# A change to a kernel

A Trainium2 kernel in raw Bass. Each change is traced through the code before it is run; then its result is given, and at the end why.

## The inputs

From the reference program:

~~~python
D_MODEL = 1024
BATCH = 1
SEQ = 256
DEPTH = 2
GRID_W = 64
CTX_LEN = 256
EPS = 1e-6
N_MOD = 9
DN_HEADS = 4
DN_HEAD_DIM = 128
DN_WIDTH = DN_HEADS * DN_HEAD_DIM
CONV_WIDTH = 3
DN_CHUNK = 64
DIFF_HEADS = 4
DIFF_QK_DIM = 64
DIFF_V_DIM = 2 * DIFF_QK_DIM
DIFF_WIDTH = DIFF_HEADS * DIFF_V_DIM
Q_BLOCK = 128
ROPE_BASE = 10000.0
RET_HEADS = 8
RET_KEY_DIM = D_MODEL // RET_HEADS
RET_VALUE_DIM = 2 * RET_KEY_DIM
RET_V_WIDTH = RET_HEADS * RET_VALUE_DIM
RET_CHUNK = 64
D_FF = 2816
N_AB_LAYERS = (DEPTH + 1) // 2
N_RET_LAYERS = DEPTH // 2
AB_SIZES = [DN_WIDTH] * 4 + [2 * DN_HEADS] * 2 + [DIFF_WIDTH] * 3
AB_IN = sum(AB_SIZES)
RET_SIZES = [RET_HEADS * RET_KEY_DIM] * 2 + [RET_V_WIDTH] * 2
RET_IN = sum(RET_SIZES)
kernel_name = "hybrid_deltanet_diffattn_retention_macaron_dit"
F32 = jnp.float32
~~~

The reference program's inputs, by name, type and shape:

~~~text
x: float32 [1, 256, 1024]
c: float32 [1, 1024]
ctx: float32 [1, 256, 1024]
c_ctx: float32 [1024]
ada_w: float32 [2, 1024, 9216]
ada_b: float32 [2, 9216]
norm_w: float32 [2, 3, 1024]
final_norm_w: float32 [1024]
ffn_w_in: float32 [2, 2, 1024, 5632]
ffn_w_out: float32 [2, 2, 2816, 1024]
ab_w_in: float32 [1, 1024, 3600]
ab_conv_w: float32 [1, 3, 1536]
dn_A_log: float32 [1, 2, 4]
dn_dt_bias: float32 [1, 2, 4]
dn_norm_w: float32 [1, 128]
diff_lambda: float32 [1, 4, 64]
diff_subln_w: float32 [1, 128]
ab_w_out: float32 [1, 1024, 1024]
ret_w_in: float32 [1, 1024, 6144]
ret_decay_logit: float32 [1, 2, 8]
ret_w_out: float32 [1, 2048, 1024]
~~~

## The kernel

This version passes the check below. Parts that the changes do not touch are left out, as marked.

~~~python
import math
import numpy as np
import concourse.bass as bass
from concourse import mybir
F32 = mybir.dt.float32
F32R = mybir.dt.float32r
BF16 = mybir.dt.bfloat16
ALU = mybir.AluOpType
ACT = mybir.ActivationFunctionType
AX = mybir.AxisListType
P = 128
D = 1024
KD = D // P
SEQ = 256
T = 2 * SEQ
NT = T // P
# ... lines 17 to 23 left out
CTX, LAT = slice(0, SEQ), slice(SEQ, T)
NEG = -1.0e30
LEVELS = 7
C_ID, C_ONE, C_TRIF, C_TRIB, C_CUTF, C_CUTB, C_ROTD, C_ROTR = range(8)
C_COSD, C_SIND = 8 * P, 8 * P + SEQ
NCONST = 8 * P + 2 * SEQ
def constants():
# ... lines 31 to 46 left out
    inv = f32(10000.0) ** (-np.arange(0, axis, 2, dtype=f32) / f32(axis))
# ... lines 48 to 68 left out
class Tally:
    def __init__(self, sem):
        self.sem, self.n, self.i, self.k = sem, 0, 0, 0
    def inc(self, instruction, by=1):
        instruction.then_inc(self.sem, by)
        self.n += by
    def now(self):
        return self.n + self.i * self.k
    def enter(self, i, k):
        self.i, self.k, self.at = i, k, self.n
    def wait_by(self, eng):
        eng.wait_ge(self.sem, self.now())
    def leave(self, rounds):
        assert self.n - self.at == self.k, (self.n, self.at, self.k)
        self.n = self.at + rounds * self.k
# ... lines 84 to 86 left out
def build(nc, a):
    sems = {}
    def sem(name):
        if name not in sems:
            sems[name] = nc.alloc_semaphore(name)
        return sems[name]
# ... lines 93 to 95 left out
    def put(name, shape, dt=F32, at=None):
        size = int(np.prod(shape[1:])) * (2 if dt == BF16 else 4)
        if at is None:
            at = cursor[0]
            cursor[0] += (size + 31) // 32 * 32
            assert cursor[0] <= end, (name, cursor[0], end)
        return nc.alloc_sbuf_tensor_at(name, shape, dt, offset=at), at
    x, _ = put("x", [P, KD, T])
    h_hi, at_h = put("h_hi", [P, KD, T], F32R)
    h_lo, _ = put("h_lo", [P, KD, T], F32R)
    w_raw = [put(f"w_raw{i}", [P, 2048])[0] for i in range(2)]
    w_hi, w_lo = [None, None], [None, None]
    w_hi[0], at_ring = put("w_hi0", [P, 2048], F32R)
    w_lo[0], _ = put("w_lo0", [P, 2048], F32R)
    w_hi[1], _ = put("w_hi1", [P, 2048], F32R)
# ... lines 111 to 117 stand in the diff
    prod, at_prod = put("prod", [P, 2, T])
    const, _ = put("const", [P, NCONST])
    mcol, _ = put("mcol", [P, 2, NADA])
    mbias, _ = put("mbias", [P, NADA])
    norm_g, _ = put("norm_g", [P, 7, KD])
    mod, _ = put("mod", [P, 6, 3, 2, KD])
    mod_tmp, _ = put("mod_tmp", [P, 2, KD])
    conv_w, _ = put("conv_w", [P, 12, 3])
    vecs, _ = put("vecs", [P, 8])
    gate_in, _ = put("gate_in", [P, 2, 32])
    small, _ = put("small", [P, 512])
    hid_hi, _ = put("hid_hi", [P, FA, T], F32R, at=at_r)
    hid_lo, _ = put("hid_lo", [P, FA, T], F32R, at=at_r + FA * T * 4)
    ada0, _ = put("ada0", [P, KD, D], at=at_r)
    c_cols = small[:, 440:440 + 2 * KD]
    KB = 1024
    dn, _ = put("dn", [P, 4, DNH, T], at=at_r)
    df, _ = put("df", [P, 3 * DFH, T], at=at_r + 32 * KB)
    df_v, _ = put("df_v", [P, NT, DFH, P], at=at_r + 56 * KB)
    df_o, _ = put("df_o", [P, NT, DFH, P], at=at_r + 64 * KB)
    k_tok, _ = put("k_tok", [P, NT, DNH, P], at=at_r + 32 * KB)
    v_tok, _ = put("v_tok", [P, NT, DNH, P], at=at_r + 40 * KB)
    dn_sq, _ = put("dn_sq", [P, 2, DNH, T], at=at_r + 48 * KB)
    gram_t, delta_t, sys_t, cut_t, inv_n, inv_t, xbuf, v_new, state, k_stage = ([None, None] for _ in range(10))
    spots = [at_r + 48 * KB + 2 * KB * i for i in range(8)] + [at_h + 2 * KB * i for i in range(12)]
    for d in range(2):
        for buf, name in ((delta_t, "decay_t"), (gram_t, "qk_t"), (sys_t, "sys_t"), (cut_t, "cut_t"),
                          (inv_n, "inv"), (inv_t, "inv_t"), (xbuf, "xbuf"), (v_new, "v_new"),
                          (state, "state"), (k_stage, "k_stage")):
            buf[d], _ = put(f"{name}{d}", [P, DNH, P], at=spots.pop(0))
    levels, _ = put("levels", [P, 2 * LEVELS * P], at=at_r + 64 * KB)
    dn_o, _ = put("dn_o", [P, NT, DNH, P], at=at_r + 16 * KB)
    y_dn, _ = put("y_dn", [P, DNH, T], at=at_r)
    o_sq, _ = put("o_sq", [P, NT * DNH, P], at=at_r + 8 * KB)
    df_sq, _ = put("df_sq", [P, NT * DFH, P], at=at_r)
    y_df, _ = put("y_df", [P, DFH, T], at=at_h + 24 * KB)
    rq, _ = put("rq", [P, RH, SEQ], at=at_r)
    rk, _ = put("rk", [P, RH, T], at=at_r + 8 * KB)
    rv, _ = put("rv", [P, NT, 2 * D], at=at_r + 24 * KB)
    rg, _ = put("rg", [P, 16, SEQ], at=at_r + 56 * KB)
    ry_hi, _ = put("ry_hi", [P, 16, SEQ], F32R, at=at_r + 56 * KB)
    ry_lo, _ = put("ry_lo", [P, 16, SEQ], F32R, at=at_r + 8 * KB)
    rc, _ = put("rc", [P, 12 * SEQ], at=at_ada)
    r_decay = [put(f"r_decay{i}", [P, 4 * SEQ], at=at_h + 4 * KB * i)[0] for i in range(2)]
    r_back = [put(f"r_back{i}", [P, 4 * SEQ], at=at_h + (8 + 4 * i) * KB)[0] for i in range(2)]
    r_probs = [put(f"r_probs{i}", [P, 4 * SEQ], at=at_h + (16 + 4 * i) * KB)[0] for i in range(2)]
    r_kst = [put(f"r_kst{i}", [P, T], at=at_h + (24 + 2 * i) * KB)[0] for i in range(2)]
    r_square, _ = put("r_square", [P, 2 * SEQ], at=at_h + 28 * KB)
    ps = nc.alloc_psum_tensor("ps", [P, 8, 512], F32)
    NRM = 4
    def c_(i):
        return const[:, i * P:(i + 1) * P]
    ident, ones = c_(C_ID), c_(C_ONE)
# ... lines 171 to 187 left out
    def tiles(key, t0):
        return lambda r: a[key][bass.ds(t0 + r, 1)].rearrange("a p n -> (a p) n")
    ffn_runs(0)
    run("diff", 6, 2048, tiles("w_ab", 0))
    run("ab", 1, D, lambda r: a["w_ab16"])
    run("conv", 6, 2048, tiles("w_ab", 6))
    run("z", 2, 2048, tiles("w_ab", 12))
    run("about", KD, D, tiles("w_ab_out", 0))
# ... lines 196 to 207 left out
        _, s0, n, _, _ = R[name]
# ... lines 209 to 230 left out
    acc_free = sem("acc_free")
    silu_done = sem("silu_done")
    hidden_hi = sem("hidden_hi")
    hidden_lo = sem("hidden_lo")
# ... lines 235 to 241 stand in the diff
    shifted = sem("shifted")
    h_hi_done = sem("h_hi_done")
    h_lo_done = sem("h_lo_done")
    ada_ready = [sem(f"ada_ready{i}") for i in range(2)]
    ada_dot = sem("ada_dot")
    loaded = sem("loaded")
    c_silu = sem("c_silu")
    norms = ["n00", "n01", "n02", "n10", "n11", "n12", "fin"]
    chunks_before = {n: KD * i for i, n in enumerate(norms)}
# ... lines 251 to 257 left out
    ADA_SHIFT = KD
    ADA_START = 2 * KD
    c_loaded, x_loaded = sem("c_loaded"), sem("x_loaded")
    ada0_ready, ada0_done = [sem(f"ada0_ready{k}") for k in range(KD)], sem("ada0_done")
    def sp_program(sp):
# ... lines 263 to 269 left out
        for dst, key in ((mbias[:], "mbias"), (norm_g[:], "norm_g"), (conv_w[:], "conv_w"),
                         (vecs[:, 0:1], "dn_norm"), (vecs[:, 1:2], "subln")):
# ... lines 272 to 274 left out
        sp.dma_start(small[:, 0:16], a["ret_decay"][0, :].partition_broadcast(P)).then_inc(loaded, 16)
        sp.dma_start(small[:, 64:320], a["lam"][0, :].partition_broadcast(P)).then_inc(loaded, 16)
# ... lines 277 to 296 left out
        sp.dma_start(a["out"], x[:, :, LAT]).then_inc(sem("out_stored"), 16)
        sp.wait_ge(sem("out_stored"), 16)
    ADA_BEFORE_DN = ADA_START + 60 + 2
    def pool_program(pool):
        def tile(t, slot, wait=True):
            if wait:
                pool.wait_ge(ada_dot, 2 * t - 2)
            index = t if isinstance(t, int) and t < ADA_SHIFT else t - ADA_START + ADA_SHIFT
# ... lines 305 to 308 left out
        for t in range(2):
            pool.wait_ge(ada_dot, 2 * (ADA_SHIFT - 1 + t))
            tile(ADA_START + t, t, wait=False)
        with pool.Fori(0, (ADA_BEFORE_DN - ADA_START - 2) // 2) as i:
            for b in range(2):
                tile(ADA_START + 2 + 2 * i + b, b)
# ... lines 315 to 320 left out
    def split_hi(act, s, slot, elems, deferred=False):
        act.wait_ge(raw_ready[slot], 8 * (s - slot) + 16)
        if not (isinstance(s, int) and s < 2):
            act.wait_ge(step_done, s - 1)
        act.activation(w_hi[slot][:, 0:elems], w_raw[slot][:, 0:elems], ACT.Copy).then_inc(hi_ready, 1)
    def act_up(act, name, cols):
        u0 = ups_before[name]
        n = cols.stop - cols.start
        def body(s, slot, r, ahead):
            act.wait_ge(step_done, s + 1)
            act.activation(sil[:, slot, 0:n], ps[:, 2 * slot, cols], ACT.Silu).then_inc(silu_done, 1)
            if ahead:
                split_hi(act, s + 2, slot, ahead)
            act.wait_ge(acc_free, s + 3)
            act.activation(hid_hi[:, bass.ds(r, 1), cols].rearrange("p a n -> p (a n)"), prod[:, slot, 0:n],
# ... lines 336 to 342 left out
    def act_square(act, norm, r, slot, cols):
        n = cols.stop - cols.start
        if not (isinstance(r, int) and chunks_before[norm] + r < 2):
            act.wait_ge(ssq_done, chunks_before[norm] + r - 1)
        act.activation(prod[:, slot, 0:n], x[:, bass.ds(r, 1), cols].rearrange("p a n -> p (a n)"),
                       ACT.Square).then_inc(sq_ready, 1)
    warm_root, _ = put("warm_root", [P, 1])
    warmed = sem("warmed")
    def act_down_norm(act, name, norm, cols):
        s0 = R[name][1]
        def body(s, slot, r, ahead):
            if ahead:
                split_hi(act, s + 2, slot, ahead)
            if isinstance(r, int) and r == KD - 1:
                act.activation(warm_root[:], vecs[:, 2:3], ACT.Sqrt).then_inc(warmed, 1)
# ... lines 358 to 367 stand in the diff
        def one(c, b):
            act.wait_ge(normed, base_c + c + 1)
            if not (isinstance(c, int) and base_c + c < 2):
                act.wait_ge(h_lo_done, base_c + c - 1)
            for st, cols in live(norm):
                last = act.activation(sil[:, b, cols], prod[:, b, cols], ACT.Identity,
                                      bias=mod[:, k, 1, st, bass.ds(c, 1)], scale=mod[:, k, 0, st, bass.ds(c, 1)])
            last.then_inc(shifted, 1)
            act.wait_ge(shifted, base_c + c + 1)
            cols = streams_of(norm)
            act.activation(h_hi[:, bass.ds(c, 1), cols].rearrange("p a n -> p (a n)"), sil[:, b, cols],
# ... lines 379 to 384 left out
    def streams_of(norm):
        return slice(live(norm)[0][1].start, T)
    def live(norm):
        return ((1, LAT),) if norm in ("n12", "fin") else ((0, CTX), (1, LAT))
    ALL = slice(0, T)
    def scalar_program(act):
        act.wait_ge(c_loaded, 48)
        act.activation(c_cols, c_cols, ACT.Silu).then_inc(c_silu, 1)
        act.activation(silu_c[:], silu_c[:], ACT.Silu).then_inc(c_silu, 1)
        act.wait_ge(sem("eps_set"), 1)
        act.wait_ge(x_loaded, 32)
        for r in range(KD):
            act_square(act, "n00", r, r % 2, ALL)
        act_root(act, "n00", 0, 1.0 / D)
# ... lines 399 to 401 left out
        act_modulate(act, "n00")
# ... lines 403 to 405 left out
        act_down_norm(act, "down0b", "n01", ALL)
        act_root(act, "n01", 0, 1.0 / D)
        act_modulate(act, "n01")
        act_ab(act)
        act_down_norm(act, "about", "n02", ALL)
        act_root(act, "n02", 0, 1.0 / D)
        act_modulate(act, "n02")
# ... lines 413 to 415 left out
        act_down_norm(act, "down1b", "n10", ALL)
# ... lines 417 to 426 left out
        act_root(act, "n12", 2, 1.0 / D)
        act_modulate(act, "n12")
        act_up(act, "up3a", LAT)
        act_plain(act, "down3a")
        act_up(act, "up3b", LAT)
        act_down_norm(act, "down3b", "fin", LAT)
        act_root(act, "fin", 2, 1.0 / D)
    order_v = Tally(sem("vector_order"))
# ... lines 435 to 438 left out
    def ada_tile(dve, t, slot):
        dve.wait_ge(ada_ready[slot], 8 * ((t if isinstance(t, int) and t < ADA_SHIFT else t - ADA_START + ADA_SHIFT) - slot) + 16)
        for st in range(2):
            if not (isinstance(t, int) and t == 0 and st == 0):
                dve.wait_ge(ada_dot, 2 * t + st)
            dve.scalar_tensor_tensor(out=ada_product[:], in0=ada_w[:, slot, :], scalar=1.0, in1=silu_c[:, st, :],
                                     op0=ALU.mult, op1=ALU.mult, accum_out=mcol[:, st, bass.ds(t, 1)]) \
               .then_inc(ada_dot, 1)
    ada_next = [0]
    def dve_up(dve, name, cols, ada):
        u0, t0 = ups_before[name], ada_next[0]
        n = cols.stop - cols.start
        def body(s, slot, r, ahead):
            dve.wait_ge(silu_done, u0 + r + 1)
            if not (isinstance(r, int) and u0 + r < 2):
                dve.wait_ge(hidden_lo, u0 + r - 1)
            dve.tensor_tensor(prod[:, slot, 0:n], sil[:, slot, 0:n], ps[:, 2 * slot + 1, cols], ALU.mult) \
               .then_inc(acc_free, 1)
# ... lines 457 to 459 left out
            dve.tensor_tensor(hid_lo[:, bass.ds(r, 1), cols].rearrange("p a n -> p (a n)"), prod[:, slot, 0:n],
                              hid_hi[:, bass.ds(r, 1), cols].rearrange("p a n -> p (a n)").bitcast(F32),
                              ALU.subtract).then_inc(hidden_lo, 1)
            for q in range(ada):
                ada_tile(dve, t0 + ada * r + q, (t0 + q) % 2)
        walk(dve, name, body, skip=2)
        ada_next[0] += ada * R[name][2]
    def dve_down(dve, name, norm_gate, streams, ada):
        k, t0 = norms.index(norm_gate), ada_next[0]
        def body(s, slot, r, ahead):
            dve.wait_ge(step_done, s + 1)
            for st, cols in streams:
                xc = x[:, bass.ds(r, 1), cols].rearrange("p a n -> p (a n)")
                last = dve.scalar_tensor_tensor(out=xc, in0=ps[:, 2 * slot, cols],
                                                scalar=mod[:, k, 2, st, bass.ds(r, 1)], in1=xc,
                                                op0=ALU.mult, op1=ALU.add)
# ... lines 476 to 485 stand in the diff
        def bias(m):
            return over(mbias[:, t + m * KD:t + (m + 1) * KD], 2)
        dve.wait_ge(ada_dot, 2 * (t + 3 * KD)) if norm != "n00" else None
        order_v.inc(dve.tensor_tensor(mod_tmp[:], mcol[:, :, t + KD:t + 2 * KD], bias(1), ALU.add))
        order_v.wait_by(dve)
        order_v.inc(dve.scalar_tensor_tensor(out=mod[:, k, 0], in0=mod_tmp[:], scalar=1.0,
                                             in1=over(norm_g[:, k, :], 2), op0=ALU.add, op1=ALU.mult))
        dve.tensor_tensor(mod[:, k, 1], mcol[:, :, t:t + KD], bias(0), ALU.add).then_inc(mod_ready, 1)
        order_v.wait_by(dve)
    def dve_gate(dve, norm):
        k = norms.index(norm)
        t = 3 * KD * k + 2 * KD
        dve.wait_ge(ada_dot, 2 * (t + KD))
        order_v.inc(dve.tensor_tensor(mod_tmp[:], mcol[:, :, t:t + KD], over(mbias[:, t:t + KD], 2), ALU.add))
        order_v.wait_by(dve)
# ... lines 501 to 516 stand in the diff
        dve.wait_ge(mod_ready, norms.index(norm) + 1)
        def flat(ap, c):
            return ap[:, bass.ds(c, 1), cols].rearrange("p a n -> p (a n)")
# ... lines 520 to 526 stand in the diff
               .then_inc(h_lo_done, 1)
        normalise(0, 0)
        normalise(1, 1)
        with dve.Fori(0, (KD - 2) // 2) as i:
# ... lines 531 to 536 left out
    BOTH = ((0, CTX), (1, LAT))
    ONLY = ((1, LAT),)
    def vector_program(dve):
        dve.memset(vecs[:, 2:3], EPS).then_inc(sem("eps_set"), 1)
        for slot in range(2):
            dve.memset(sil[:, slot], 0.0).then_inc(acc_free, 1)
        dve.wait_ge(c_silu, 2)
        for t in range(ADA_SHIFT):
            ada_tile(dve, t, t % 2)
        dve.wait_ge(x_loaded, 32)
        dve_rstd(dve, "n00", 0)
# ... lines 548 to 550 left out
        order_v.inc(dve.tensor_scalar(vecs[:, 1:2], vecs[:, 1:2], 1.0 - LAMBDA_INIT, None, ALU.mult))
        dve.wait_ge(ada0_done, 1)
        dve.tensor_copy(mcol[:, :, ADA_SHIFT:ADA_START],
                        ps[:, 5, 0:2 * KD].rearrange("p (n s) -> p s n", s=2)).then_inc(ada_dot, 2 * KD)
        ada_next[0] = ADA_START
        dve.wait_ge(ada_dot, 2 * ADA_START)
        dve_mod(dve, "n00")
        dve_modulate(dve, "n00")
        dve_up(dve, "up0a", ALL, 2)
# ... lines 560 to 569 stand in the diff
        dve_mod(dve, "n02")
        dve_rstd(dve, "n02", 0)
        dve_modulate(dve, "n02")
        dve_gate(dve, "n02")
# ... lines 574 to 583 stand in the diff
        dve_up(dve, "up2b", ALL, 0)
        dve_down(dve, "down2b", "n10", BOTH, 0)
        dve_mod(dve, "n11")
        dve_rstd(dve, "n11", 0)
        dve_modulate(dve, "n11")
        dve_ret(dve)
        dve_gate(dve, "n11")
        dve_down(dve, "retout", "n11", ONLY, 0)
        dve_mod(dve, "n12")
        dve_rstd(dve, "n12", 2)
        dve_modulate(dve, "n12")
        dve_gate(dve, "n12")
        dve_up(dve, "up3a", LAT, 0)
        dve_down(dve, "down3a", "n12", ONLY, 0)
        dve_up(dve, "up3b", LAT, 0)
        dve_down(dve, "down3b", "n12", ONLY, 0)
        dve_rstd(dve, "fin", 2)
# ... lines 601 to 607 stand in the diff
            hi = w_hi[slot][:, off + k * P:off + (k + 1) * P]
            lo = w_lo[slot][:, off + k * P:off + (k + 1) * P]
            pe.matmul(out, lo, rhs_hi(k), start=first and k == 0, stop=False)
            pe.matmul(out, hi, rhs_lo(k), start=False, stop=False)
            mm = pe.matmul(out, hi, rhs_hi(k), start=False, stop=last and k == nk - 1)
        return mm
    def pe_ready(pe, s):
        pe.wait_ge(lo_ready, s + 1)
        pe.wait_ge(acc_free, s + 1)
    def pair_products(pe, s, slot, cols, norm=None):
        pe_ready(pe, s)
        for k in range(KD if norm else 0):
            pe.wait_ge(h_lo_done, chunks_before[norm] + k + 1)
            for u in range(2):
                mm = products(pe, ps[:, 2 * slot + u, cols], slot, u * D + k * P, 1, lambda _: h_hi[:, k, cols],
                              lambda _: h_lo[:, k, cols], k == 0, k == KD - 1)
        for u in range(0 if norm else 2):
            mm = products(pe, ps[:, 2 * slot + u, cols], slot, u * D, KD,
                          lambda k: h_hi[:, k, cols], lambda k: h_lo[:, k, cols])
        mm.then_inc(step_done, 1)
    def pe_pairs(pe, name, cols, norm=None):
        def body(s, slot, r, ahead):
            pair_products(pe, s, slot, cols, norm if isinstance(r, int) and r == 0 else None)
# ... lines 631 to 641 stand in the diff
        def body(s, slot, r, ahead):
            pe_ready(pe, s)
            if up and isinstance(r, int) and r == 0:
                pe.wait_ge(hidden_lo, up - 1)
            off = s
            for k in range(nk):
                if up and isinstance(r, int) and r == 0 and k == nk - 1:
                    pe.wait_ge(hidden_lo, up)
                if ready and isinstance(r, int) and r == 0:
# ... lines 651 to 655 left out
                mm = pe.matmul(ps[:, 2 * slot, cols], whi, hi(k), start=False, stop=k == nk - 1)
            mm.then_inc(step_done, 1)
            if norm and not (isinstance(r, int) and r == 0):
                pe_ssq(pe, norm, r - 1, 1 - slot, t0)
# ... lines 660 to 668 stand in the diff
            pe_pairs(pe, name, cols, norm=of if part == "a" else None)
            pe_down(pe, f"down{j}{part}", nf, lambda k: hid_hi[:, k, cols], lambda k: hid_lo[:, k, cols], cols,
                    norm=norm if part == "b" else None, up=ups_before[name] + nf, t0=t0)
    def tensor_program(pe):
        pe.wait_ge(x_loaded, 32)
        for r in range(KD):
            pe_ssq(pe, "n00", r, r % 2, 0)
        pe.wait_ge(c_silu, 1)
        for k in range(KD):
            pe.wait_ge(ada0_ready[k], 16)
            for n in range(KD):
                mm = pe.matmul(ps[:, 5, 2 * n:2 * n + 2], ada0[:, k, n * P:(n + 1) * P],
# ... lines 681 to 703 stand in the diff
    ab_turned, ab_placed = sem("ab_turned"), sem("ab_placed")
    gates, _ = put("gates", [P, 12, 32])
    ab_tok, G_Y, G_ABS, G_EXP, G_S, G_S2, G_POLY, G_OUT = (gates[:, n, :] for n in range(8))
    log_decay, beta, g_tmp = gates[:, 8, :], gates[:, 9, :], gates[:, 10, :]
    ab_raw, _ = put("ab_raw", [P, NT, 16])
    qk_inv = small[:, 460:492].rearrange("p (w t h) -> p w t h", w=2, t=NT)
    qk_root = small[:, 16:48].rearrange("p (w t h) -> p w t h", w=2, t=NT)
    dsm, _ = put("dsm", [P, 2, 6, 4])
    la_stage, _ = put("la_stage", [P, 2, 4])
    attn_s, _ = put("attn_s", [P, 6])
    attn_n, _ = put("attn_n", [P, 2, 12])
    at_probs = [put(f"at_probs{i}", [P, 2, T], at=at_r + 4 * KB * i)[0] for i in range(2)]
    at_mixed = [put(f"at_mixed{i}", [P, T], at=at_r + (8 + 2 * i) * KB)[0] for i in range(2)]
    at_turned = [put(f"at_turned{i}", [P, T], at=at_r + (12 + 2 * i) * KB)[0] for i in range(2)]
    abs_ready, exp_ready = sem("abs_ready"), sem("exp_ready")
    def dve_softplus(dve, y, out, n, use):
        ab, ex, s, s2, p = (g[:, 0:n] for g in (G_ABS, G_EXP, G_S, G_S2, G_POLY))
        order_v.inc(dve.tensor_scalar(ab, y, -1.0, None, ALU.mult))
        order_v.wait_by(dve)
        dve.tensor_tensor(ab, ab, y, ALU.max).then_inc(abs_ready, 1)
        dve.wait_ge(exp_ready, use)
        order_v.inc(dve.tensor_scalar(s, ex, 2.0, None, ALU.add))
        order_v.wait_by(dve)
        order_v.inc(dve.reciprocal(s2, s))
        order_v.wait_by(dve)
        order_v.inc(dve.tensor_tensor(s, ex, s2, ALU.mult))
        order_v.wait_by(dve)
        order_v.inc(dve.tensor_tensor(s2, s, s, ALU.mult))
        order_v.wait_by(dve)
        order_v.inc(dve.tensor_scalar(p, s2, 1.0 / 17.0, None, ALU.mult))
        for term in range(7, 0, -1):
            order_v.wait_by(dve)
            order_v.inc(dve.scalar_tensor_tensor(out=p, in0=p, scalar=1.0 / (2 * term + 1), in1=s2,
                                                 op0=ALU.add, op1=ALU.mult))
        order_v.wait_by(dve)
        order_v.inc(dve.scalar_tensor_tensor(out=p, in0=p, scalar=1.0, in1=s, op0=ALU.add, op1=ALU.mult))
        order_v.inc(dve.tensor_scalar(ab, y, 0.0, None, ALU.max))
        order_v.wait_by(dve)
        order_v.inc(dve.scalar_tensor_tensor(out=out, in0=p, scalar=2.0, in1=ab, op0=ALU.mult, op1=ALU.add))
        order_v.wait_by(dve)
    def act_softplus(act, n, use):
        act.wait_ge(abs_ready, use)
        act.activation(G_EXP[:, 0:n], G_ABS[:, 0:n], ACT.Exp, scale=-1.0).then_inc(exp_ready, 1)
# ... lines 747 to 754 left out
    def pe_diff(pe):
        pe.wait_ge(acc_free, S_DIFF_END + 2)
# ... lines 757 to 805 left out
    def act_diff(act):
# ... lines 807 to 812 left out
        for n in range(len(ATTN) + 2):
            if n < len(ATTN):
# ... lines 815 to 818 left out
                for m in range(2):
                    last = act.activation(at_probs[n % 2][:, m, 0:nk], ps[:, 2 * (n % 2) + m, 0:nk], ACT.Exp,
                                          bias=st[:, 2 + m:3 + m], scale=0.125, accum_out=st[:, 4 + m:5 + m])
                last.then_inc(probs_done, 1)
# ... lines 823 to 833 left out
    def dve_diff(dve):
# ... lines 835 to 848 left out
        for m in range(2):
            last = dve.tensor_tensor(sil[:, 0, m * 64:(m + 1) * 64],
# ... lines 851 to 853 left out
        dve.tensor_reduce(attn_s[:, 0:2], sil[:, 0, 0:128].rearrange("p (m d) -> p m d", m=2), AX.X, ALU.add) \
           .then_inc(lam_sum, 1)
        dve.wait_ge(lam_exp, 1)
        order_v.inc(dve.tensor_tensor(attn_s[:, 4:5], attn_s[:, 3:4], attn_s[:, 2:3], ALU.subtract))
        order_v.wait_by(dve)
        order_v.inc(dve.tensor_scalar(attn_s[:, 5:6], attn_s[:, 4:5], LAMBDA_INIT, None, ALU.subtract))
        order_v.wait_by(dve)
        for n in range(len(ATTN) + 1):
            if n >= 1:
                nk, st, probs, mixed = ATTN[n - 1][2], attn_n[:, (n - 1) % 2], at_probs[(n - 1) % 2], at_mixed[(n - 1) % 2]
                dve.wait_ge(probs_done, n)
                order_v.inc(dve.reciprocal(st[:, 6:8], st[:, 4:6]))
# ... lines 866 to 868 left out
                order_v.inc(dve.tensor_tensor(st[:, 8:9], st[:, 7:8], attn_s[:, 5:6], ALU.mult))
                order_v.inc(dve.tensor_scalar(mixed[:, 0:nk], probs[:, 0, 0:nk], st[:, 6:7], None, ALU.mult))
# ... lines 871 to 873 left out
            if n < len(ATTN):
                nk, st = ATTN[n][2], attn_n[:, n % 2]
                dve.wait_ge(scores_done, n + 1)
                order_v.inc(dve.tensor_reduce(st[:, 0:2], ps[:, 2 * (n % 2):2 * (n % 2) + 2, 0:nk], AX.X, ALU.max))
                order_v.wait_by(dve)
                dve.tensor_scalar(st[:, 2:4], st[:, 0:2], -0.125, None, ALU.mult).then_inc(max_done, 1)
    conv_center, conv_out = sem("conv_center"), sem("conv_out")
# ... lines 881 to 887 left out
    def act_conv(act):
        def body(s, slot, r, ahead):
            act.wait_ge(step_done, s + 1)
            if not (isinstance(r, int) and r == 0):
                act.wait_ge(conv_out, r)
            for u in range(2):
                act.activation(prod[:, u, :], ps[:, 2 * slot + u, :], ACT.Copy,
# ... lines 895 to 898 left out
            act.wait_ge(acc_free, s + 3)
            act.activation(dnf[:, bass.ds(2 * r, 2), :], prod[:], ACT.Silu).then_inc(conv_out, 1)
        walk(act, "conv", body, skip=2)
        act.wait_ge(conv_out, 6)
# ... lines 903 to 915 stand in the diff
            for side, (dst, src, tap) in enumerate(((slice(1, SEQ), slice(0, SEQ - 1), 0), (slice(0, SEQ - 1), slice(1, SEQ), 2))):
                for u in range(2):
                    out = prod[:, u, :].rearrange("p (a t) -> p a t", a=2)[:, :, dst]
                    tap_w = conv_w[:, bass.ds(2 * r + u, 1), tap:tap + 1].rearrange("p a b -> p (a b)")
                    last = dve.scalar_tensor_tensor(
                        out=out, in0=ps[:, 2 * slot + u, :].rearrange("p (a t) -> p a t", a=2)[:, :, src],
                        scalar=tap_w, in1=out, op0=ALU.mult, op1=ALU.add)
                if side == 0:
                    order_v.inc(last)
                    order_v.wait_by(dve)
            last.then_inc(acc_free, 1)
# ... lines 927 to 929 left out
        def z_body(s, slot, r, ahead):
            dve.wait_ge(step_done, s + 1)
            dve.wait_ge(conv_out, 6 + r)
            dve.tensor_copy(prod[:], ps[:, 2 * slot:2 * slot + 2, :]).then_inc(acc_free, 1)
            split_lo(dve, s + 2, slot, ahead)
            if r == 0:
                dve.wait_ge(qk_rooted, 1)
                dve.reciprocal(qk_inv[:], qk_root[:]).then_inc(qk_inverse, 1)
                dve.wait_ge(qk_inverse, 1)
                order_v.inc(dve.tensor_scalar(qk_inv[:, 0], qk_inv[:, 0], P ** -0.5, None, ALU.mult))
# ... lines 940 to 945 left out
    def pe_turn_ab16(pe):
        pe.wait_ge(acc_free, S_AB + 3)
        for t in range(NT):
            mm = pe.transpose(ps[:, 7, t * P:(t + 1) * P], sil[:, 1, t * P:(t + 1) * P], ident)
        mm.then_inc(ab_turned, 1)
    def dve_ab16(dve):
        dve.wait_ge(step_done, S_AB + 1)
        dve.tensor_copy(sil[:, 1], ps[:, 2 * (S_AB % 2), :]).then_inc(acc_free, 1)
# ... lines 954 to 957 left out
    def act_gate_exps(act):
        act_softplus(act, 32, 1)
# ... lines 960 to 963 left out
    def dve_gates(dve):
# ... lines 965 to 973 left out
        dve.reciprocal(beta, g_tmp).then_inc(gates_ready, 1)
# ... lines 975 to 978 left out
    def act_df_norm(act):
# ... lines 980 to 983 left out
        act.activation(df_stat[1], df_stat[0], ACT.Sqrt, bias=vecs[:, 2:3], scale=1.0 / P).then_inc(df_rooted, 1)
# ... lines 985 to 991 left out
    def pe_turn_df(pe):
        pe.wait_ge(df_scaled, 1)
        for t in range(NT):
# ... lines 995 to 998 left out
            for h in range(DFH):
                mm = pe.transpose(ps[:, (7, 4)[t % 2], h * P:(h + 1) * P], df_o[:, t, h, :], ident)
            mm.then_inc(df_turned, 1)
    def act_turn_df(act):
        for t in range(NT):
            act.wait_ge(df_turned, t + 1)
            act.activation(y_df[:, :, t * P:(t + 1) * P], ps[:, (7, 4)[t % 2], :].rearrange("p (h d) -> p h d", h=4),
                           ACT.Copy, scale=vecs[:, 1:2]).then_inc(df_placed, 1)
    def pe_qk_sums(pe):
        pe.wait_ge(qk_squared, 1)
        for w in range(2):
            for t in range(NT):
                for h in range(DNH):
                    col = 16 * w + 4 * t + h
                    mm = pe.matmul(ps[:, NRM, col:col + 1], dn_sq[:, w, h, t * P:(t + 1) * P], ones[:, 0:1],
                                   start=col == 0, stop=True, skip_group_check=True)
        mm.then_inc(qk_summed, 1)
    def pe_turn_kv(pe):
        pe.wait_ge(acc_free, S_Z_END + 2)
        pe.wait_ge(qk_inverse, 1)
        for t in range(NT):
# ... lines 1020 to 1023 left out
            for h in range(DNH):
                mm = pe.transpose(ps[:, t % 2, h * P:(h + 1) * P], dn[:, 1, h, tt], ident)
            mm.then_inc(k_turned, 1)
            for h in range(DNH):
                mm = pe.transpose(ps[:, 2 + t % 2, h * P:(h + 1) * P], dn[:, 2, h, tt], ident)
# ... lines 1029 to 1032 left out
    def pe_turn_back(pe, t):
# ... lines 1034 to 1036 left out
        for h in range(DNH):
            mm = pe.transpose(ps[:, 5 + t % 2, h * P:(h + 1) * P], k_tok[:, t, h, :], ident)
        mm.then_inc(k_back, 1)
    def act_turn_kv(act):
        act_turn_df(act)
        act.dma_start(levels[:], a["levels"]).then_inc(levels_ready, 16)
        for t in range(NT + 1):
            if t < NT:
                act.wait_ge(v_turned_dn, t + 1)
                act.activation(v_tok[:, t].rearrange("p h d -> p (h d)"), ps[:, 2 + t % 2, :], ACT.Copy) \
                   .then_inc(v_tok_done, 1)
            if t:
# ... lines 1049 to 1054 stand in the diff
            dve.tensor_tensor(k_tok[:, t], ps[:, t % 2, :].rearrange("p (h d) -> p h d", h=4),
                              spread(qk_inv[:, 1, t, :], P), ALU.mult).then_inc(k_tok_done, 1)
        for d in range(2):
            dve.memset(state[d][:], 0.0).then_inc(sem("state_zero"), 1)
# ... lines 1059 to 1061 left out
    DVE_ST = stages(["CUT", "DSUB", "SYS", "QKM", "M0", "T0", "U0", "M1"]
                    + [f"{n}{l + 1 if n == 'M' else l}" for l in range(1, LEVELS - 1) for n in ("M", "T", "U")]
# ... lines 1064 to 1186 left out
    def dve_deltanet(dve):
        dve.wait_ge(levels_ready, 16)
        with dve.Fori(0, 2) as stream:
            for b in range(2):
# ... lines 1191 to 1193 left out
                for d in range(2):
                    s = dsm[:, d]
                    need(dve, dn_act, ACT_ST, d, it, "EL")
                    for h in range(DNH):
                        last = dve.scalar_tensor_tensor(out=delta_t[d][:, h, :], in0=bank4(0, d)[:, h, :],
                                                        scalar=s[:, 0, h:h + 1], in1=c_(CUTS[d]),
                                                        op0=ALU.subtract, op1=ALU.min)
                    last.then_inc(dn_dve[d], 1)
                    dve.tensor_tensor(s[:, 2], bank4(0, d)[:, :, LAST[d]], s[:, 0], ALU.subtract).then_inc(dn_dve[d], 1)
                for d in range(2):
                    need(dve, dn_act, ACT_ST, d, it, "DEC")
                    need(dve, dn_pe, PE_ST, d, it, "QK")
                    for h in range(DNH):
                        last = dve.scalar_tensor_tensor(out=sys_t[d][:, h, :], in0=bank4(2, d)[:, h, :],
                                                        scalar=beta_of(d, h), in1=delta_t[d][:, h, :],
                                                        op0=ALU.mult, op1=ALU.mult)
                    last.then_inc(dn_dve[d], 1)
# ... lines 1211 to 1213 left out
                for d in range(2):
                    need(dve, dn_pe, PE_ST, d, it, "X0")
                    dve.tensor_tensor(inv_n[d][:], over(ident, 4), bank4(0, d), ALU.subtract).then_inc(dn_dve[d], 1)
                    dve.tensor_tensor(inv_t[d][:], over(ident, 4), cut_t[d][:], ALU.subtract).then_inc(dn_dve[d], 1)
# ... lines 1218 to 1245 left out
                for d in range(2):
# ... lines 1247 to 1255 left out
                    for h in range(DNH):
                        last = dve.scalar_tensor_tensor(out=state[d][:, h, :], in0=state[d][:, h, :],
                                                        scalar=dsm[:, d, 4, h:h + 1], in1=bank4(3, d)[:, h, :],
                                                        op0=ALU.mult, op1=ALU.add)
                    last.then_inc(dn_dve[d], 1)
# ... lines 1261 to 1274 left out
    def act_merge(act):
# ... lines 1276 to 1279 left out
        act.activation(warm_root[:], vecs[:, 2:3], ACT.Sqrt).then_inc(warmed, 1)
# ... lines 1281 to 1285 left out
        act.activation(o_stat[1], o_stat[0], ACT.Sqrt, bias=vecs[:, 2:3], scale=1.0 / P).then_inc(o_rooted, 1)
# ... lines 1287 to 1354 left out
    def dve_ab(dve):
        def body(s, slot, r, ahead):
            dve.wait_ge(step_done, s + 1)
            dve.tensor_copy(df[:, bass.ds(2 * r, 2), :], ps[:, 2 * slot:2 * slot + 2, :]).then_inc(acc_free, 1)
# ... lines 1359 to 1372 left out
    tables_ready, decays_ready = sem("tables_ready"), sem("decays_ready")
    lg, _ = put("lg", [P, 32])
    rs, _ = put("rs", [P, 2, 6])
# ... lines 1376 to 1395 left out
    def pool_retention(pool):
        pool.wait_ge(ada_dot, 2 * NADA)
# ... lines 1398 to 1405 left out
    def pe_rotate(pe, s, slot, r):
        pe.wait_ge(acc_free, s + 3)
        pe.matmul(ps[:, 5 + slot, :], c_(C_ROTR), sil[:, slot, :], start=True, stop=True).then_inc(rrot, 1)
    def pe_ret(pe):
        def lagged(name, cols, follow):
            s0, n = R[name][1], R[name][2]
            def body(s, slot, r, ahead):
                pair_products(pe, s, slot, cols, "n11" if name == "retq" and isinstance(r, int) and r == 0 else None)
                if not (isinstance(r, int) and r == 0):
# ... lines 1415 to 1417 left out
        lagged("retq", LAT, lambda s, slot, r: pe_rotate(pe, s, slot, r))
        lagged("retk", ALL, lambda s, slot, r: pe_rotate(pe, s, slot, r))
        def turn_v(s, slot, r):
            pe.wait_ge(acc_free, s + 3)
            if not (isinstance(r, int) and r == 0):
# ... lines 1423 to 1425 left out
            for u in range(2):
                for t in range(NT):
                    mm = pe.transpose(ps[:, 5 + t // 2, (t % 2) * 256 + u * P:(t % 2) * 256 + (u + 1) * P],
                                      sil[:, u, t * P:(t + 1) * P], ident)
            mm.then_inc(v_turned, 1)
        lagged("retv", ALL, turn_v)
        pe_pairs(pe, "retg", LAT)
        pe.wait_ge(acc_free, S_RG + 8 + 2)
        def body(h, b, has):
# ... lines 1435 to 1453 left out
            if has(-1):
                pe.wait_ge(r_scaled, h)
                for f in range(2):
                    for qt in range(2):
                        mm = pe.transpose(ps[:, 7 - b, f * 256 + qt * P:f * 256 + (qt + 1) * P],
                                          prod[:, 1 - b, qt * 256 + f * P:qt * 256 + (f + 1) * P], ident)
                mm.then_inc(r_turned, 1)
        head_slots(pe, body)
# ... lines 1462 to 1467 stand in the diff
            if not (isinstance(r, int) and r == 0):
                place_v(r - 1)
        def place_v(r):
# ... lines 1471 to 1475 left out
        def g_body(s, slot, r, ahead):
            if ahead:
                split_hi(act, s + 2, slot, ahead)
            act.wait_ge(acc_free, s + 3)
# ... lines 1480 to 1486 stand in the diff
            if has(1):
                if has(-1):
                    act.wait_ge(r_weighed, h)
                lf, lb = lg[:, bass.ds(h + 1, 1)], lg[:, bass.ds(9 + h, 1)]
# ... lines 1491 to 1498 left out
            if has(0):
# ... lines 1500 to 1504 left out
                for qt in range(2):
                    last = act.activation(r_square[:, qt * 256:(qt + 1) * 256], ps[:, 4 + b, qt * 256:(qt + 1) * 256],
                                          ACT.Square, accum_out=rs[:, b, qt:qt + 1])
                last.then_inc(r_squared, 1)
                act.wait_ge(r_squared, h + 1)
                act.activation(rs[:, b, 2:4], rs[:, b, 0:2], ACT.Sqrt, bias=vecs[:, 2:3], scale=1.0 / 256) \
                   .then_inc(r_rooted, 1)
        head_slots(act, body)
    def dve_ret(dve):
        def rope(r, slot, out, total):
            dve.wait_ge(rrot, total + r + 1)
            dve.tensor_tensor(prod2[slot], ps[:, 5 + slot, :].rearrange("p (a t) -> p a t", a=2), over(SIN_R, 2), ALU.mult)
            order_v.inc(dve.tensor_tensor(out, sil2[slot], over(COS_R, 2), ALU.mult))
# ... lines 1518 to 1521 left out
        def k_out(r):
            return rk[:, bass.ds(2 * r, 2), LAT]
        dve.wait_ge(tables_ready, 16)
        for name, out, total in (("retq", q_out, 0), ("retk", k_out, 4)):
            s0, n = R[name][1], R[name][2]
            def body(s, slot, r, ahead):
# ... lines 1528 to 1530 left out
                dve.tensor_copy(sil2[slot], ps[:, 2 * slot:2 * slot + 2, LAT]).then_inc(acc_free, 1)
                if ahead:
                    split_lo(dve, s + 2, slot, ahead)
                if r >= 1:
                    rope(r - 1, 1 - slot, out(r - 1), total)
            for r in range(n):
# ... lines 1537 to 1542 stand in the diff
                dve.wait_ge(v_turned, r)
            else:
                dve.wait_ge(rroped, 8)
            dve.tensor_copy(sil[:], ps[:, 2 * slot:2 * slot + 2, :]).then_inc(acc_free, 1)
# ... lines 1547 to 1549 left out
        def g_body(s, slot, r, ahead):
            dve.wait_ge(step_done, s + 1)
            if isinstance(r, int) and r == 0:
                dve.wait_ge(v_turned, 8)
            if not (isinstance(r, int) and r < 2):
                dve.wait_ge(g_placed, r - 1)
            dve.tensor_copy(sil2[0 if slot == S_RG % 2 else 1], ps[:, 2 * slot:2 * slot + 2, LAT]).then_inc(acc_free, 1)
# ... lines 1557 to 1566 stand in the diff
                dve.wait_ge(r_rooted, h)
                dve.reciprocal(r[:, 4:6], r[:, 2:4]).then_inc(r_inverse, 1)
                dve.wait_ge(r_inverse, h)
                for qt in range(2):
                    last = dve.tensor_scalar(prod[:, 1 - b, qt * 256:(qt + 1) * 256],
                                             ps[:, 5 - b, qt * 256:(qt + 1) * 256], r[:, 4 + qt:5 + qt], None, ALU.mult)
                last.then_inc(r_scaled, 1)
# ... lines 1574 to 1660 left out
~~~

## The check

Each version is built for the chip and then run in the instruction-level simulator with its race detector on. The run must end, and the outputs must be finite and agree with the reference within bounds. A version can fail by a data race, a semaphore race, a deadlock, NaN or inf, wrong values, a read of memory that it has not written, or a refusal by the build. The simulator fills memory that was never written with NaN and refuses most reads of bytes that still belong to an earlier tile. The race detector takes semaphore waits and drains, with what follows from them, as order. Queue order serves between TensorE's matmuls and transposes, except in the row-tile case below; on another engine it does not order a compute instruction's write after an earlier compute instruction's read, whatever the distance. It also counts as data races, when nothing orders them, two engines on one PSUM bank and 32-partition quadrant, reads included; two matmuls from different row tiles of one tiling mode into one bank and quadrant; and two Pool instructions in which different Q7 cores both read or both write the same 16 partitions, the cores being counted from each operand's start partition. A wait on an engine's compute instruction covers its earlier compute instructions. Most reads of SBUF or PSUM bytes last written under another tensor's name are refused, padding included.

## Change 1, to the kernel above

~~~diff
--- before.py
+++ after.py
@@ -111,7 +111,8 @@
     w_lo[1], _ = put("w_lo1", [P, 2048], F32R)
     ada_w, at_ada = put("ada_w", [P, 2, D])
     silu_c, _ = put("silu_c", [P, 2, D])
-    ada_product, _ = put("ada_product", [P, D], BF16)
+    ada_product, at_scratch = put("ada_product", [P, D], BF16)
+    rstd, _ = put("rstd", [P, T], at=at_scratch)
     at_r = cursor[0]
     cursor[0] += 72 * 1024
     sil, at_sil = put("sil", [P, 2, T])
@@ -235,7 +236,6 @@
     sq_ready = sem("sq_ready")
     ssq_done = sem("ssq_done")
     root_done = sem("root_done")
-    diag_done = sem("diag_done")
     rstd_done = sem("rstd_done")
     mod_ready = sem("mod_ready")
     normed = sem("normed")
@@ -358,10 +358,13 @@
             act.wait_ge(acc_free, s + 3)
             act_square(act, norm, r, slot, cols)
         walk(act, name, body)
+    ADA_BY_NORM = {"n00": ADA_SHIFT, "n01": ADA_START + 59, "n10": ADA_START + 60 + 59}
     def act_root(act, norm, t0, scale):
         k = norms.index(norm)
+        if norm in ADA_BY_NORM:
+            act.wait_ge(ada_dot, 2 * ADA_BY_NORM[norm])
         act.wait_ge(ssq_done, chunks_before[norm] + KD)
-        act.activation(small[:, 320 + 16 * k + t0:320 + 16 * k + NT], ps[:, NRM, t0:NT], ACT.Sqrt, bias=vecs[:, 2:3],
+        act.activation(rstd[:, t0 * P:T], ps[:, NRM, t0 * P:T], ACT.Sqrt, bias=vecs[:, 2:3],
                        scale=scale).then_inc(root_done, 1)
     def act_modulate(act, norm):
         k, base_c = norms.index(norm), chunks_before[norm]
@@ -476,10 +479,12 @@
             last.then_inc(acc_free, 1)
             if ahead:
                 split_lo(dve, s + 2, slot, ahead)
-            if ada:
+            if ada and not (ada == 2 and isinstance(r, int) and r == KD - 1):
                 ada_tile(dve, t0 + r, (t0 + slot + R[name][1]) % 2)
         walk(dve, name, body)
         ada_next[0] += R[name][2] if ada else 0
+    def dve_left_tile(dve):
+        ada_tile(dve, ada_next[0] - 1, (ada_next[0] - 1) % 2)
     def dve_mod(dve, norm):
         k = norms.index(norm)
         t = 3 * KD * k
@@ -501,16 +506,8 @@
         order_v.inc(dve.tensor_scalar(mod[:, k, 2], mod_tmp[:], 1.0 if k % 3 == 1 else 0.5, None, ALU.mult))
         order_v.wait_by(dve)
     def dve_rstd(dve, norm, t0):
-        k = norms.index(norm)
-        root = small[:, 320 + 16 * k:320 + 16 * k + NT]
-        inv = small[:, 328 + 16 * k:328 + 16 * k + NT]
-        dve.wait_ge(root_done, k + 1)
-        dve.wait_ge(acc_free, 2)
-        order_v.inc(dve.reciprocal(inv[:, t0:NT], root[:, t0:NT]))
-        order_v.wait_by(dve)
-        for t in range(t0, NT):
-            last = dve.tensor_scalar(sil[:, 0, t * P:(t + 1) * P], ident, inv[:, t:t + 1], None, ALU.mult)
-        last.then_inc(diag_done, 1)
+        dve.wait_ge(root_done, norms.index(norm) + 1)
+        dve.reciprocal(rstd[:, t0 * P:T], rstd[:, t0 * P:T]).then_inc(rstd_done, 1)
     def dve_modulate(dve, norm):
         base_c, cols = chunks_before[norm], streams_of(norm)
         dve.wait_ge(rstd_done, norms.index(norm) + 1)
@@ -520,7 +517,7 @@
         def normalise(c, b):
             if not (isinstance(c, int) and base_c + c < 2):
                 dve.wait_ge(shifted, base_c + c - 1)
-            dve.tensor_tensor(prod[:, b, cols], flat(x, c), ps[:, NRM, cols], ALU.mult).then_inc(normed, 1)
+            dve.tensor_tensor(prod[:, b, cols], flat(x, c), rstd[:, cols], ALU.mult).then_inc(normed, 1)
         def lo_part(c, b):
             dve.wait_ge(h_hi_done, base_c + c + 1)
             dve.tensor_tensor(flat(h_lo, c), sil[:, b, cols], flat(h_hi, c).bitcast(F32), ALU.subtract) \
@@ -560,10 +557,11 @@
         dve_gate(dve, "n00")
         dve_down(dve, "down0a", "n00", BOTH, 1)
         dve_up(dve, "up0b", ALL, 2)
-        dve_down(dve, "down0b", "n00", BOTH, 1)
+        dve_down(dve, "down0b", "n00", BOTH, 2)
         dve_mod(dve, "n01")
         dve_rstd(dve, "n01", 0)
         dve_modulate(dve, "n01")
+        dve_left_tile(dve)
         dve_ab(dve)
         dve_gate(dve, "n01")
         dve_down(dve, "about", "n01", BOTH, 0)
@@ -574,10 +572,11 @@
         dve_up(dve, "up1a", ALL, 2)
         dve_down(dve, "down1a", "n02", BOTH, 1)
         dve_up(dve, "up1b", ALL, 2)
-        dve_down(dve, "down1b", "n02", BOTH, 1)
+        dve_down(dve, "down1b", "n02", BOTH, 2)
         dve_mod(dve, "n10")
         dve_rstd(dve, "n10", 0)
         dve_modulate(dve, "n10")
+        dve_left_tile(dve)
         dve_gate(dve, "n10")
         dve_up(dve, "up2a", ALL, 0)
         dve_down(dve, "down2a", "n10", BOTH, 1)
@@ -601,7 +600,7 @@
         dve.wait_ge(rstd_done, len(norms))
         for c in range(KD):
             last = dve.scalar_tensor_tensor(out=x[:, c, LAT], in0=x[:, c, LAT], scalar=norm_g[:, 6, c:c + 1],
-                                            in1=ps[:, NRM, LAT], op0=ALU.mult, op1=ALU.mult)
+                                            in1=rstd[:, LAT], op0=ALU.mult, op1=ALU.mult)
         last.then_inc(sem("out_ready"), 1)
     def products(pe, out, slot, off, nk, rhs_hi, rhs_lo, first=True, last=True):
         for k in range(nk):
@@ -631,11 +630,8 @@
         walk(pe, name, body, skip=2)
     def pe_ssq(pe, norm, r, slot, t0):
         pe.wait_ge(sq_ready, chunks_before[norm] + r + 1)
-        off = t0 * P
-        for t in range(t0, NT):
-            mm = pe.matmul(ps[:, NRM, t:t + 1], prod[:, slot, t * P - off:(t + 1) * P - off], ones[:, 0:1],
-                           start=isinstance(r, int) and r == 0 and t == t0,
-                           stop=isinstance(r, int) and r == KD - 1, skip_group_check=True)
+        mm = pe.matmul(ps[:, NRM, t0 * P:T], ones, prod[:, slot, 0:T - t0 * P], start=isinstance(r, int) and r == 0,
+                       stop=isinstance(r, int) and r == KD - 1)
         mm.then_inc(ssq_done, 1)
     def pe_down(pe, name, nk, hi, lo, cols, norm=None, up=None, t0=0, ready=None):
         s0 = R[name][1]
@@ -660,9 +656,6 @@
         walk(pe, name, body, skip=2)
         if norm:
             pe_ssq(pe, norm, KD - 1, (s0 + KD - 1) % 2, t0)
-    def pe_rstd(pe, norm, t0):
-        pe.wait_ge(diag_done, norms.index(norm) + 1)
-        pe.matmul(ps[:, NRM, t0 * P:T], ones, sil[:, 0, t0 * P:T], start=True, stop=True).then_inc(rstd_done, 1)
     def pe_ffn(pe, j, cols, of, norm, t0):
         for part, nf in (("a", FA), ("b", FB)):
             name = f"up{j}{part}"
@@ -681,23 +674,16 @@
                                c_cols[:, 2 * k:2 * k + 2], start=k == 0 and n == 0, stop=k == KD - 1,
                                skip_group_check=True)
         mm.then_inc(ada0_done, 1)
-        pe_rstd(pe, "n00", 0)
         pe_ffn(pe, 0, ALL, "n00", "n01", 0)
-        pe_rstd(pe, "n01", 0)
         pe_ab(pe)
         pe_down(pe, "about", KD, lambda k: h_hi[:, k, :], lambda k: h_lo[:, k, :], ALL, norm="n02",
                 ready=lambda k: pe.wait_ge(y_lo_done, k + 1))
-        pe_rstd(pe, "n02", 0)
         pe_ffn(pe, 1, ALL, "n02", "n10", 0)
-        pe_rstd(pe, "n10", 0)
         pe_ffn(pe, 2, ALL, "n10", "n11", 0)
-        pe_rstd(pe, "n11", 0)
         pe_ret(pe)
         pe_down(pe, "retout", 16, lambda k: ry_hi[:, k, :], lambda k: ry_lo[:, k, :], LAT, norm="n12", t0=2,
                 ready=lambda k: pe.wait_ge(r_lo, k // 2 + 1))
-        pe_rstd(pe, "n12", 2)
         pe_ffn(pe, 3, LAT, "n12", "fin", 2)
-        pe_rstd(pe, "fin", 2)
     dnf = dn[:].rearrange("p a h t -> p (a h) t")
     S_AB = R["ab"][1]
     S_Z_END = R["about"][1]
@@ -903,13 +889,15 @@
         act.activation(dn_sq[:], dn[:, 0:2], ACT.Square).then_inc(qk_squared, 1)
         def z_body(s, slot, r, ahead):
             split_hi(act, s + 2, slot, ahead)
-            act.wait_ge(acc_free, s + 3)
-            act.activation(dnf[:, 12 + 2 * r:14 + 2 * r, :], prod[:], ACT.Silu).then_inc(conv_out, 1)
             if r == 0:
+                act.wait_ge(acc_free, s + 3)
+                act_silu_z(act, 0)
                 act.wait_ge(qk_summed, 1)
                 act.activation(qk_root[:].rearrange("p w t h -> p (w t h)"), ps[:, NRM, 0:32], ACT.Sqrt,
                                bias=vecs[:, 2:3]).then_inc(qk_rooted, 1)
         walk(act, "z", z_body)
+    def act_silu_z(act, r):
+        act.activation(dnf[:, 12 + 2 * r:14 + 2 * r, :], prod[:], ACT.Silu).then_inc(conv_out, 1)
     def dve_conv(dve):
         def body(s, slot, r, ahead):
             dve.wait_ge(conv_center, 2 * r + 2)
@@ -1049,6 +1037,8 @@
                 act.wait_ge(k_back, t)
                 act.activation(dn[:, 1, :, (t - 1) * P:t * P],
                                ps[:, 6 - t % 2, :].rearrange("p (h d) -> p h d", h=4), ACT.Copy).then_inc(k_feat_done, 1)
+        act.wait_ge(acc_free, S_Z_END + 2)
+        act_silu_z(act, 1)
     def dve_turn_kv(dve):
         for t in range(NT):
             dve.wait_ge(k_turned, t + 1)
@@ -1462,6 +1452,7 @@
     def act_ret(act):
         act_plain(act, "retq")
         act_plain(act, "retk")
+        act_softplus(act, 16, 2)
         def v_body(s, slot, r, ahead):
             if ahead:
                 split_hi(act, s + 2, slot, ahead)
@@ -1480,7 +1471,6 @@
             act.activation(rg[:, bass.ds(2 * r, 2), :], sil2[0 if slot == S_RG % 2 else 1], ACT.Silu) \
                .then_inc(g_placed, 1)
         walk(act, "retg", g_body)
-        act_softplus(act, 16, 2)
         act.wait_ge(decays_ready, 1)
         act.wait_ge(tables_ready, 16)
         def body(h, b, has):
@@ -1537,6 +1527,10 @@
                 s = s0 + r
                 body(s, s % 2, r, ELEMS[s + 2])
             rope(n - 1, (s0 + n - 1) % 2, out(n - 1), total)
+        order_v.inc(dve.tensor_scalar(G_Y[:, 0:16], small[:, 0:16], -1.0, None, ALU.mult))
+        order_v.wait_by(dve)
+        dve_softplus(dve, G_Y[:, 0:16], lg[:, 16:32], 16, 2)
+        dve.tensor_scalar(lg[:, 0:16], lg[:, 16:32], -1.0, None, ALU.mult).then_inc(decays_ready, 1)
         def v_body(s, slot, r, ahead):
             dve.wait_ge(step_done, s + 1)
             if not (isinstance(r, int) and r == 0):
@@ -1557,10 +1551,6 @@
             if ahead:
                 split_lo(dve, s + 2, slot, ahead)
         walk(dve, "retg", g_body, skip=2)
-        order_v.inc(dve.tensor_scalar(G_Y[:, 0:16], small[:, 0:16], -1.0, None, ALU.mult))
-        order_v.wait_by(dve)
-        dve_softplus(dve, G_Y[:, 0:16], lg[:, 16:32], 16, 2)
-        dve.tensor_scalar(lg[:, 0:16], lg[:, 16:32], -1.0, None, ALU.mult).then_inc(decays_ready, 1)
         def body(h, b, has):
             if has(-1):
                 r = rs[:, 1 - b]
~~~

### Trace

1. The hunks, in order.
 - SBUF: `rstd` [P, T] fp32 is placed at the offset of `ada_product` [P, D] BF16.
 - `diag_done` goes.
 - `act_root` gains a wait on `ada_dot` for n00, n01 and n10, and writes `rstd` instead of `small`, reading bank 4 (`NRM`).
 - `dve_down` with ada == 2 leaves out tile r = 7; `dve_left_tile` does it later.
 - `dve_rstd` becomes one in-place reciprocal that increments `rstd_done`.
 - `normalise` and the final scaling read `rstd`, not PSUM.
 - down0b and down1b take ada 2; the left tile follows `dve_modulate` of n01 and n10.
 - `pe_ssq` becomes one ones-matmul into bank 4; `pe_rstd` and its seven calls go.
 - Silu of z trip 1 moves from `z_body` to the end of `act_turn_kv`.
 - The second softplus moves to between retk and retv on ACT and DVE.

2. Overlay size and names. `ada_product` is 1024 × 2 = 2048 bytes per partition and `rstd` is 512 × 4 = 2048, so the spans coincide. `rc` at `at_ada` is 12 × 256 × 4 = 12288 bytes, while `ada_product` begins after `ada_w` and `silu_c`, at 16384 past `at_ada`; no overlap. Does any read find bytes under the other name? `ada_product` is only ever an `out=`. Each read of `rstd` follows an `act_root` write of the same columns: 0:512 for t0 = 0, and 256:512 for n12 and fin, whose readers use `LAT`. The naming question closes.

3. Ada counts. FA + FB is 2816 / 128 = 22, so each of the first two FFNs has 22 × 2 + 16 = 60 tiles. For n00, tiles 0..7 give `ada_dot` 16 = 2 × 8. The copy adds 16 for tiles 8..15, so FFN 0 starts at tile 16. Its tiles are 16..75, and 75 is left out, so the count before the n01 root is 150 = 2 × (16 + 59). For FFN 1, tiles 76..135 leave out 135, and 270 = 2 × 135 matches. FFN 2's eight tiles, 136..143, end at 144 = 6 norms × 24. Only DVE increments `ada_dot` and it reaches each value before it needs that root. Each added wait can be met and is met by one increment sequence.

4. Left tile arguments. In the loop the slot is (t0 + slot + s0) % 2, that is, the parity of t0 + r; 75 % 2 = 1 agrees with it. The readiness wait for t = 75 uses 67 − 1 = 66, so 544, the usual value. Pool's load of tile 77 waits for 2 × 77 − 2 = 152, which the left tile supplies before `dve_ab`. Needs are met: mod n01 needs 96, gate n01 96, mod n02 and its gate 144, mod n10 192. The skip relies on `walk` giving r = 7 as an int; `walk` is left out. `act_down_norm` tests `r == KD - 1` the same way in the same `walk` form, and `ahead` is a Python value that changes at the section's end, which fits a peeled last trip.

5. Can a DVE write of `ada_product` race with reads of `rstd` by `normalise`? Queue order does not order a write after a read on DVE. `lo_part(c)` waits `h_hi_done` at base_c + c + 1; ACT's increment comes after `act.wait_ge(normed, base_c + c + 1)`. With chunk 7's lo part done, all eight reads are covered before the left tile or up0a's tiles issue. The wait on `h_hi_done` closes it.

6. Can ACT write `rstd` against an unfinished `ada_product` write or earlier `rstd` read? n00, n01 and n10 have the explicit waits. Before n02, the left tile precedes `dve_ab` on DVE, and ACT waits `acc_free` in the about section, which covers earlier DVE instructions. Before n11, tiles 136..143 precede up2b's `acc_free`. n12 and fin have no new tiles. Old reads of `rstd` were covered by ACT's `normed` waits. No unordered pair is left.

7. ACT to DVE, and DVE to itself. `dve.wait_ge(root_done, k + 1)` orders the reciprocal after ACT. The Trainium skill warns that DVE's drain does not make a same-engine read after write safe; `dve.wait_ge(rstd_done, ...)` stands before `normalise` and before the final scaling, so the semaphore is there. `rstd_done` gets one increment per norm, seven in all. Both inputs of `normalise` start at partition 0, which is one quadrant.

8. Bank 4. The matmul has stationary `ones`, moving `prod[:, slot, 0:T - t0 * P]`, 512 or 256 columns; `act_square` fills exactly `n` of them. At most 512 fp32 columns is one bank, the limit the Trainium skill states. start falls on r = 0: in `pe_down` the call for r − 1 = 0 comes in trip 1, peeled by skip=2. The group is one region, so losing `skip_group_check` fits. All 128 output rows hold the column sum, so sqrt then reciprocal gives the same factor as the diagonal route.

9. Does dropping `pe_rstd` remove an order PE needed? It made PE wait for ACT's read of bank 4. The next square sum waits `sq_ready`, incremented by ACT after that root. In the FFNs and retq, the first pair waits `h_lo_done` of the new norm, later than the root; `pe_ab`'s own start is left out. After n00's sums PE writes bank 5 only. `prod`, read by PE in the sum, is overwritten by `normalise` only after `root_done`, which follows `ssq_done`. `sil[:, 0]` loses a writer and a reader together, and the dropped `acc_free >= 2` guarded only that write.

10. Deferred z silu. Trip 0: ACT waits s + 3 and writes dnf 12:14, making `conv_out` 7. DVE trip 1 waits 6 + 1 = 7, then overwrites `prod`. The last z step is S_Z_END − 1, so its usual wait is S_Z_END + 2, the moved value. dnf 14:16 lies at `at_r` + 28 to 32 KiB, away from `k_tok`, `dn_o` (16 to 24 KiB) and `levels`. Does anything overwrite `prod` first? The printed DVE work there, `dve_turn_kv` and `dve_deltanet`, writes `k_tok`, `state` and the chunk tiles. Later DVE work waits on ACT stages behind the silu. A wait for `conv_out` 8 before `dve_turn_kv` would be a cycle, but the lines after `z_body` are left out.

11. Moved softplus. ACT has issued the splits for steps up to retv's second before waiting `abs_ready` 2, since retk's trips split s + 2. DVE can therefore finish retk and its last rope, which needs `rrot` from PE; PE there waits on DVE's `acc_free` and `lo_ready`. DVE then raises `abs_ready`, ACT raises `exp_ready` 2, and both go on to retv. `small[:, 0:16]` is loaded at the start, `lg` has its own space, and the final negation follows `order_v.wait_by`. No wait circle forms.

12. Weighing. The riskiest new access is ACT's write of `rstd` over `ada_product`; it is closed by `act.wait_ge(ada_dot, 2 * ADA_BY_NORM[norm])` and, the other way, by `h_hi_done`. What remains is the unprinted lines around `z_body` and `walk`. The forecast is that the version passes.

Verdict before the run: it passes the check (chance of passing: 84 in 100).

### Result

The version passed the check.

## Why change 1 passed

A near version failed with a data race:

~~~text
RaceCondition: Single-core race (core 0)
WRITE(rstd_61) without proper synchronization with prior op WRITE(ada_product_60) which is DVE instruction #7, but this WRITE is only synchronized with DVE instructions through #1.
[cut]
~~~

From that version to this one (the hunks that bear on the fault; 4 others are left out):

~~~diff
--- before.py
+++ after.py
@@ -359,6 +359,9 @@
             act_square(act, norm, r, slot, cols)
         walk(act, name, body)
+    ADA_BY_NORM = {"n00": ADA_SHIFT, "n01": ADA_START + 59, "n10": ADA_START + 60 + 59}
     def act_root(act, norm, t0, scale):
         k = norms.index(norm)
+        if norm in ADA_BY_NORM:
+            act.wait_ge(ada_dot, 2 * ADA_BY_NORM[norm])
         act.wait_ge(ssq_done, chunks_before[norm] + KD)
         act.activation(rstd[:, t0 * P:T], ps[:, NRM, t0 * P:T], ACT.Sqrt, bias=vecs[:, 2:3],
@@ -477,8 +480,10 @@
             if ahead:
                 split_lo(dve, s + 2, slot, ahead)
-            if ada:
+            if ada and not (ada == 2 and isinstance(r, int) and r == KD - 1):
                 ada_tile(dve, t0 + r, (t0 + slot + R[name][1]) % 2)
         walk(dve, name, body)
         ada_next[0] += R[name][2] if ada else 0
+    def dve_left_tile(dve):
+        ada_tile(dve, ada_next[0] - 1, (ada_next[0] - 1) % 2)
     def dve_mod(dve, norm):
         k = norms.index(norm)
@@ -553,8 +558,9 @@
         dve_down(dve, "down0a", "n00", BOTH, 1)
         dve_up(dve, "up0b", ALL, 2)
-        dve_down(dve, "down0b", "n00", BOTH, 1)
+        dve_down(dve, "down0b", "n00", BOTH, 2)
         dve_mod(dve, "n01")
         dve_rstd(dve, "n01", 0)
         dve_modulate(dve, "n01")
+        dve_left_tile(dve)
         dve_ab(dve)
         dve_gate(dve, "n01")
@@ -567,8 +573,9 @@
         dve_down(dve, "down1a", "n02", BOTH, 1)
         dve_up(dve, "up1b", ALL, 2)
-        dve_down(dve, "down1b", "n02", BOTH, 1)
+        dve_down(dve, "down1b", "n02", BOTH, 2)
         dve_mod(dve, "n10")
         dve_rstd(dve, "n10", 0)
         dve_modulate(dve, "n10")
+        dve_left_tile(dve)
         dve_gate(dve, "n10")
         dve_up(dve, "up2a", ALL, 0)
~~~

The weak place is the shared storage: `rstd` is put at `at_scratch`, the offset of `ada_product`, and a different engine writes it. DVE writes `ada_product` in `ada_tile`; ACT writes `rstd` in `act_root`. No buffer name or queue orders the two engines, so a semaphore wait must.

The near version lacked that wait. Its message names `WRITE(rstd_61)` against `WRITE(ada_product_60)`, DVE instruction #7, with ACT synchronised only through #1. Likely this is the n00 root: ACT had waited `eps_set`, the first DVE memset, and then only `x_loaded` and `ssq_done`, while `ada_tile` was still writing the scratch.

Now `act.wait_ge(ada_dot, 2 * ADA_BY_NORM[norm])` asks for 16 at n00, the sum of eight tiles with two increments each. For n01 and n10 it asks for 150 and 270. Those values cover every tile issued so far only because `dve_down` with ada 2 skips the last tile (75 or 135) and `dve_left_tile` writes it after `dve_modulate`, whose `h_hi_done` waits follow the reads of `rstd`.

The deciding rule comes from the check and the message: accesses of the same bytes by two engines, at least one of them a write, need a wait. Keeping the wait at 150 without the skipped tile was not run.

On a chip. No chip run of this version is shown, and a pass in the simulator leaves that open.

The trace in hindsight. Steps 3, 5 and 6 decided it: the added `ada_dot` waits cover the scratch writes, and `h_hi_done` covers the reads before the scratch is written again. Recounted: 16, 150 and 270 agree with tiles 0..7, 16..74 and 75..134 plus the 16 of the copy. Steps 4 and 8 lean on the unprinted `walk`, step 5 on the unprinted call for chunk 7, step 10 on the lines after `z_body`, step 11 on the unprinted `act_plain`. The pass settles for the simulator that the deferred silu and the moved softplus make no cycle and no race.

To carry over. When a buffer is laid over scratch that another engine writes, check at each reuse, the first included, that the overwriting engine waits for a count that covers every scratch write issued so far, and that later scratch writes come after the last read.
